# A change to a kernel

A Trainium2 kernel in raw Bass. Each change is traced through the code before it is run; then its result is given, and at the end why.

## The inputs

From the reference program:

~~~python
D_MODEL = 1024
BATCH = 1
SEQ = 256
DEPTH = 2
D_FF = 2816
RWKV_HEADS = 8
RWKV_HEAD_DIM = 64
RWKV_WIDTH = RWKV_HEADS * RWKV_HEAD_DIM
RWKV_DECAY_RANK = 32
RWKV_A_RANK = 32
RWKV_GATE_RANK = 96
MLSTM_HEADS = 4
MLSTM_HEAD_DIM = 128
MLSTM_WIDTH = MLSTM_HEADS * MLSTM_HEAD_DIM
MLSTM_CONV = 4
MLSTM_CHUNK = 128
RWKV_COLS = 3 * RWKV_WIDTH + RWKV_DECAY_RANK + RWKV_A_RANK + RWKV_GATE_RANK
MLSTM_COLS = 4 * MLSTM_WIDTH + 2 * MLSTM_HEADS
GATE_COLS = 2 * D_MODEL
N_IN = RWKV_COLS + MLSTM_COLS + GATE_COLS
RMS_EPS = 1e-6
RWKV_GN_EPS = 64e-5
MLSTM_NORM_EPS = 1e-5
L2_EPS = 1e-12
kernel_name = 'hybrid_rwkv7_mlstm_macaron_adaln'
~~~

The reference program's inputs, by name, type and shape:

~~~text
x: float32 [1, 256, 1024]
c: float32 [1, 1024]
ada_w: float32 [2, 1024, 9216]
ada_b: float32 [2, 9216]
norm_g: float32 [2, 3, 1024]
ffn_w_in: float32 [2, 2, 1024, 5632]
ffn_w_out: float32 [2, 2, 2816, 1024]
mix_w_in: float32 [2, 1024, 5800]
rwkv_mu: float32 [2, 1696]
rwkv_w0: float32 [2, 512]
rwkv_w_up: float32 [2, 32, 512]
rwkv_a0: float32 [2, 512]
rwkv_a_up: float32 [2, 32, 512]
rwkv_g_up: float32 [2, 96, 512]
rwkv_k_k: float32 [2, 512]
rwkv_k_a: float32 [2, 512]
rwkv_r_k: float32 [2, 8, 64]
rwkv_ln_g: float32 [2, 512]
rwkv_ln_b: float32 [2, 512]
mlstm_conv_w: float32 [2, 4, 1024]
mlstm_conv_b: float32 [2, 1024]
mlstm_gate_b: float32 [2, 8]
mlstm_ln_g: float32 [2, 512]
branch_w_rwkv: float32 [2, 512, 1024]
branch_w_mlstm: float32 [2, 512, 1024]
mix_w_out: float32 [2, 1024, 1024]
final_g: float32 [1024]
~~~

## The kernel

This version passes the check below. Parts that the changes do not touch are left out, as marked.

~~~python
from contextlib import ExitStack
import numpy as np
import concourse.bass as bass
from concourse import mybir
F32 = mybir.dt.float32
ALU = mybir.AluOpType
ACT = mybir.ActivationFunctionType
AXX = mybir.AxisListType.X
P = 128
D = 1024
KT = D // P
T = 256
TT = T // P
DEPTH = 2
FF = 2816
NC = FF // P
# ... lines 17 to 47 left out
UNITS = 2
# ... lines 49 to 60 left out
DECAY = float(np.exp(-0.5))
# ... lines 62 to 66 left out
R_ADA, R_NORM, ROWS_A = 0, 72, 96
RB_MU, RB_MUWA, RB_MUG, RB_W0, RB_A0, RB_KK, RB_KA, RB_RK, RB_LNG, RB_LNB = 0, 12, 13, 14, 18, 22, 26, 30, 34, 38
RB_CW, RB_CB, RB_MLG, RB_BI, RB_BF, ROWS_B = 42, 74, 82, 86, 87, 88
N_PARAM_DMAS = 20
class Steps:
    def __init__(self, name, numbers, sem):
        self.name, self.sem = name, sem
        self.known = numbers.get(name)
        self.numbers = numbers
# ... lines 76 to 85 stand in the diff
    def close(self):
        self.numbers[self.name] = self.labels
    def at(self, l, label):
        if self.known is None:
            return self.sem, 1
        return self.sem, self.known[(l, label)]
    def last(self, l=None):
        return self.sem, self.count
def trunk(nc, numbers, x_in, c_in, ada_w, ada_b, norm_g, ffn_w_in, ffn_w_out, mix_w_in, rwkv_mu, rwkv_w0,
          rwkv_w_up, rwkv_a0, rwkv_a_up, rwkv_g_up, rwkv_k_k, rwkv_k_a, rwkv_r_k, rwkv_ln_g, rwkv_ln_b,
          conv_w, conv_b, gate_b, mlstm_ln_g, branch_r, branch_m, w_out, final_g, out):
    with ExitStack() as ctx:
        def sb(name, shape):
            return ctx.enter_context(nc.sbuf_tensor(name, shape, F32))
        def sem(name):
            return ctx.enter_context(nc.semaphore(name))
        def view(flat, *shape):
            names = "abcd"[:len(shape)]
            return flat.rearrange("p (" + " ".join(names) + ") -> p " + " ".join(names),
                                  **dict(zip(names, shape)))
        x = sb("x", [P, KT, T])
        xn = sb("xn", [P, TT, D])
        hT = sb("hT", [P, KT, T])
# ... lines 109 to 113 left out
        mod = sb("mod", [P, 72])
        mod_next = sb("mod_next", [P, 16])
        gate_c = sb("gate_c", [P, KT])
# ... lines 117 to 124 stand in the diff
        rows_b = sb("rows_b", [P, P])
        par_a = sb("par_a", [P, P])
# ... lines 127 to 130 left out
        ident = sb("ident", [P, P])
        ones = sb("ones", [P, T])
# ... lines 133 to 139 left out
        eps = sb("eps", [P, 4])
        raw = sb("raw", [P, 12, T + 1])
# ... lines 142 to 152 left out
        arena = sb("arena", [P, 16128])
# ... lines 154 to 160 left out
        hid = carve(2, T)
        sil = carve(2, T)
# ... lines 163 to 192 left out
        h_s = view(xt_flat[:, 256:640], 6, 64)
        d_in, d_ex, d_neg, d_end = (view(p2_flat, 4, T)[:, n, :] for n in range(4))
# ... lines 195 to 201 stand in the diff
        branch_gates = view(arena[:, 0:1024], 2, 2, T)
        merged = view(xn[:, :, :].rearrange("p a b -> p (a b)"), KT, T)
        yn_r = xn[:, :, 0:512]
        yn_m = xn[:, :, 512:1024]
        ps = ctx.enter_context(nc.psum_tensor("ps", [P, 8, 512], F32))
        def quad(b):
            return view(ps[:, b, :], 4, P)
        def duo(b):
            return view(ps[:, b, :], 2, T)
        slot_full = [sem(f"slot_full{s}") for s in range(SLOTS)]
        slot_free = sem("slot_free")
        ada_full = [sem(f"ada_full{s}") for s in range(2)]
        first_full = [sem(f"first_full{s}") for s in range(6)]
# ... lines 215 to 217 left out
        g_full = sem("g_full")
        params_full = sem("params_full")
        stored = sem("stored")
        gu_ready = sem("gu_ready")
        sil_ready = sem("sil_ready")
        hid_ready = sem("hid_ready")
        PE = Steps("pe_done", numbers, sem("pe_done"))
        DV = Steps("dve_done", numbers, sem("dve_done"))
        AC = Steps("act_done", numbers, sem("act_done"))
        PO = Steps("pool_done", numbers, sem("pool_done"))
        def slot_of(l, use):
            return (l * USES + use) % SLOTS
        def landed(l, use):
            u = l * USES + use
            return slot_full[u % SLOTS], 16 * sum(FILL[n % USES] for n in range(u % SLOTS, u + 1, SLOTS))
        def freed(l, use):
            return slot_free, l * USES + use - SLOTS + 1
# ... lines 235 to 241 stand in the diff
        @block.sync
        def _(sp):
            def chunk(l, half, c):
                use = half * (NC + N_MIX) + c
                slot, col = slot_of(l, use), c * P
                if l or use >= SLOTS:
                    sp.wait_ge(*freed(l, use))
# ... lines 249 to 255 left out
            def ffn(l, half):
                for c in range(NC):
                    chunk(l, half, c)
            sp.dma_start(rows_c[:, :], c_in.rearrange("a (k p) -> (a k) p", p=P)).then_inc(c_full, 16)
            sp.dma_start(xn[:, :, :], x_in.rearrange("b (t p) d -> p (b t) d", p=P)).then_inc(x_full, 16)
            for u in range(2, 8):
                sp.dma_start(ada_first[:, u - 2], ada_rows(0, u // UNITS * BLOCK, u % UNITS))\
                  .then_inc(first_full[u - 2], 16)
            for l in range(DEPTH):
# ... lines 265 to 267 left out
                for b, pieces in enumerate(PROJ):
                    use = NC + b
                    slot, wide = slot_of(l, use), sum(w for _, w in pieces)
                    sp.wait_ge(*freed(l, use))
                    dst = view(ring[:, slot, 0:8 * wide], 8, wide)
# ... lines 273 to 277 left out
                for ct in range(KT):
                    use = NC + N_PROJ + ct
                    slot, cols = slot_of(l, use), slice(ct * P, ct * P + P)
                    sp.wait_ge(*freed(l, use))
# ... lines 282 to 289 left out
                for n in range(N_OUT):
                    use = NC + N_PROJ + N_MERGE + n
                    slot = slot_of(l, use)
                    sp.wait_ge(*freed(l, use))
                    sp.dma_start(view(ring[:, slot, 0:2048], 8, 256),
# ... lines 295 to 306 stand in the diff
        @block.gpsimd
        def _(po):
            def fill(tile, value, label=None):
                if PO.last(None)[1]:
                    po.wait_ge(*PO.last(None))
                po.memset(tile, value).then_inc(*PO.step(label))
            def keep(tile, op, base, pattern, cm, other, label=None):
                po.wait_ge(*PO.last(None))
                po.affine_select(out=tile, in_=tile, compare_op=op, fill=other, base=base,
                                 pattern=pattern, channel_multiplier=cm).then_inc(*PO.step(label))
# ... lines 317 to 357 left out
            for n in (2, 1):
                po.wait_ge(*PO.last(None))
                po.tensor_tensor(mask_n[:, n, :], mask_n[:, n, :], mask_n[:, n - 1, :], ALU.subtract)\
                  .then_inc(*PO.step("constants" if n == 1 else None))
            for l in range(DEPTH):
                for half in range(2):
                    for n, (layer, col) in enumerate(ada_blocks(l, half)):
                        for h in range(UNITS):
                            u = (ADA_BEFORE[l, half] + n) * UNITS + h
                            po.wait_ge(ada_done, 4 * units_summed(u - 2))
                            unit(layer, col, u)
            PO.close()
        @block.scalar
# ... lines 371 to 399 stand in the diff
                ll = slice(l, l + 1)
                params = (
                    (rows_a[R_ADA:R_ADA + 72, :], rows(ada_b[ll, :])),
                    (rows_a[R_NORM:R_NORM + 24, :], norm_g[ll, :, :].rearrange("a n (r p) -> (a n r) p", p=P)),
                    (rows_b[RB_MU:RB_MU + 12, :], rows(rwkv_mu[ll, 0:C_WA])),
                    (rows_b[RB_MUWA:RB_MUWA + 1, 0:64], rwkv_mu[ll, C_WA:C_G]),
                    (rows_b[RB_MUG:RB_MUG + 1, 0:96], rwkv_mu[ll, C_G:C_Q]),
                    (rows_b[RB_W0:RB_W0 + 4, :], rows(rwkv_w0[ll, :])),
                    (rows_b[RB_A0:RB_A0 + 4, :], rows(rwkv_a0[ll, :])),
                    (rows_b[RB_KK:RB_KK + 4, :], rows(rwkv_k_k[ll, :])),
                    (rows_b[RB_KA:RB_KA + 4, :], rows(rwkv_k_a[ll, :])),
                    (rows_b[RB_RK:RB_RK + 4, :], rwkv_r_k[ll, :, :].rearrange("a (r h) n -> (a r) (h n)", h=2)),
                    (rows_b[RB_LNG:RB_LNG + 4, :], rows(rwkv_ln_g[ll, :])),
                    (rows_b[RB_LNB:RB_LNB + 4, :], rows(rwkv_ln_b[ll, :])),
                    (rows_b[RB_CW:RB_CW + 32, :], conv_w[ll, :, :].rearrange("a w (r p) -> (a w r) p", p=P)),
                    (rows_b[RB_CB:RB_CB + 8, :], rows(conv_b[ll, :])),
                    (rows_b[RB_MLG:RB_MLG + 4, :], rows(mlstm_ln_g[ll, :])),
                    (rows_b[RB_BI:RB_BI + 1, 0:4], gate_b[ll, 0:4]),
                    (rows_b[RB_BF:RB_BF + 1, 0:4], gate_b[ll, 4:8]),
                    (up_wa[0:32, 0, :], rwkv_w_up[ll, :, :].rearrange("a r n -> (a r) n")),
                    (up_wa[32:64, 1, :], rwkv_a_up[ll, :, :].rearrange("a r n -> (a r) n")),
                    (up_g[:, :], rwkv_g_up[ll, :, :].rearrange("a r n -> (a r) n")),
                )
# ... lines 423 to 429 stand in the diff
                    act(x[:, 4 * n:4 * n + 4, t * P:t * P + P], quad(2 * t + n), ACT.Copy, f"x {t} {n}")
# ... lines 431 to 444 stand in the diff
                act(raw_wa[:, 1:T + 1], ps[0:64, 6, 0:256], ACT.Copy)
                act(raw_g[:, 1:T + 1], ps[0:96, 6, 256:512], ACT.Copy, "low rank")
# ... lines 447 to 474 left out
                ac.wait_ge(*PE.at(l, "k turned"))
                ac.wait_ge(*DV.at(l, "cols_m"))
                for h in range(NH):
                    act(wk[:, h, :], quad(5)[:, h, :], ACT.Copy, "wk" if h == 3 else None,
                        scale=cols_m[:, 16 + h:17 + h])
# ... lines 480 to 484 left out
                for g in range(2):
                    for q in range(2):
# ... lines 487 to 491 left out
                        act(aa, ps[:, 4, 256:512], ACT.Sigmoid, f"sigmoids {p}",
                            bias=par_b[:, RB_A0 + p:RB_A0 + p + 1])
                        act(sq, raw[:, 4 + p, 1:T + 1], ACT.Square, f"kk squared {p}",
                            scale=par_b[:, RB_KK + p:RB_KK + p + 1])
# ... lines 496 to 501 left out
                        for c in range(4):
                            act(d_end[:, 64 * c:64 * c + 64], cum[:, 64 * c:64 * c + 64], ACT.Exp,
                                scale=DECAY, bias=nle[:, c:c + 1])
                        act(pend[:, q, :], nle[:, :], ACT.Exp, f"decays {p}")
                        ac.wait_ge(*PE.at(l, f"turned {p} 0"))
                        act(v_tm[:, q, :, :], view(ps[:, 0, 0:256], 2, P), ACT.Copy)
                        act(az[:, 4 * q:4 * q + 4, 0:64], view(ps[:, 0, 256:512], 4, 64), ACT.Copy, f"turned {p} 0")
                        ac.wait_ge(*PE.at(l, f"turned {p} 1"))
# ... lines 510 to 513 left out
                    def copy(label, dst, bank):
                        for n in range(2):
                            ac.wait_ge(*PE.at(l, f"{label} {g} {n}"))
# ... lines 517 to 528 left out
                act(stat[:, 1, :], stat[:, 1, :], ACT.Sqrt, "r deviation", scale=1.0 / 64, bias=eps[:, 1:2])
                for ct in range(KT):
                    ac.wait_ge(*PE.at(l, f"gates {ct}"))
# ... lines 532 to 555 stand in the diff
            V = nc.vector
            def link(l, ins, label=None):
                ins.then_inc(*DV.step(label))
                dv.wait_ge(*DV.last(l))
            def free(ins, label=None):
                ins.then_inc(*DV.step(label))
            def ada_unit(u, sums, stage, full):
                dv.wait_ge(*full)
                dst = ada_acc[:, u // UNITS % 2, :]
                for k in range(4):
                    n, kk_ = 4 * sums + k, 4 * (u % UNITS) + k
                    if kk_ == 0:
                        V.tensor_scalar(dst, stage[:, 0, :], cond[:, 0:1], None, ALU.mult).then_inc(ada_done, 1)
                    else:
                        dv.wait_ge(ada_done, n)
                        V.scalar_tensor_tensor(dst, stage[:, k, :], cond[:, kk_:kk_ + 1], dst,
                                               ALU.mult, ALU.add).then_inc(ada_done, 1)
            def ada_block(u, sums, place, label):
                dv.wait_ge(ada_done, 4 * (sums + 1))
                link(None, V.transpose(ada_turn[:, :], ada_acc[:, u // UNITS % 2, :]))
                free(V.tensor_reduce(ada_red[:, place, :], view(ada_turn[:, :], 16, 32), AXX, ALU.add), label)
            def ada_of_chunk(l, half, c):
                for n in units_of_chunk(l, half, c):
                    u = ADA_BEFORE[l, half] * UNITS + n
                    ada_unit(u, units_summed(u) - 1, ada_stage[:, u % 2], unit_landed(u))
                    if n % UNITS:
                        ada_block(u, units_summed(u) - 1, n // UNITS, f"ada {half} {n // UNITS}")
            def factors(l, name, gate, shift, factor, gain_rows):
                if gate is not None:
                    free(V.tensor_scalar(gate_c[:, :], mod[:, gate:gate + 8], factor, factor, ALU.mult, ALU.add),
# ... lines 586 to 606 stand in the diff
                    dv.wait_ge(*PE.at(l, f"Y {name} {b}"))
# ... lines 608 to 616 stand in the diff
                    V.tensor_tensor(hid[:, c % 2, :], sil[:, c % 2, :], ps[:, 4 + c % 2, 256:512], ALU.mult)\
                     .then_inc(hid_ready, 1)
                    ada_of_chunk(l, half, c)
                    if c == NC - 3:
                        dv.wait_ge(*PE.at(l, f"ada {half}"))
                        if half == 0:
                            link(l, V.tensor_tensor(mod[:, 16:40], ps[:, 7, 0:24], par_a[:, R_ADA + 16:R_ADA + 40],
                                                    ALU.add), "ada 0 read")
                            factors(l, "half 0", 16, 24, 0.5, R_NORM + 8)
                        else:
                            last = l + 1 == DEPTH
# ... lines 628 to 637 stand in the diff
                link(l, V.tensor_copy(par_b[:, 0:ROWS_B], ps[:, 7, 256:256 + ROWS_B]), label)
# ... lines 639 to 644 stand in the diff
            def head_norm(l, y4, groups, size, name):
                mean, var = stat[:, 0, 0:groups], stat[:, 1, 0:groups]
# ... lines 647 to 659 left out
                link(l, V.reciprocal(var, var))
# ... lines 661 to 667 stand in the diff
                    ada_block(u, sums, u // UNITS, f"ada {u // UNITS}")
# ... lines 669 to 695 stand in the diff
                dv.wait_ge(*AC.at(l, "low rank"))
                shift(raw_wa[:, 1:T + 1], raw_wa[:, 0:T], par_b[0:64, RB_MUWA:RB_MUWA + 1], low_wa[:, :], None,
# ... lines 698 to 740 left out
                scale = float(P) ** -0.5
# ... lines 742 to 767 left out
                for g in range(2):
# ... lines 769 to 814 left out
                    def grow(label, n):
                        dv.wait_ge(*PE.at(l, f"{label} {g} {n}"))
# ... lines 817 to 854 left out
                for p in range(4):
                    scratch = y_tmp[:, p % 2, :]
                    dv.wait_ge(*PE.at(l, f"y turned {p // 2}"))
# ... lines 858 to 863 left out
                for ct in range(KT):
# ... lines 865 to 867 left out
                    link(l, V.tensor_tensor(sg, sg, duo(6 + ct % 2), ALU.mult), f"merged {ct}")
# ... lines 869 to 890 stand in the diff
            def mm(out_, lhsT, rhs, start=True, stop=True, **kw):
                return nc.tensor.matmul(out_, lhsT, rhs, start=start, stop=stop, **kw)
# ... lines 893 to 906 stand in the diff
                red = ada_red[:, first:first + blocks, :].rearrange("p a (b c) -> p (a b) c", c=4)
                for b in range(4):
                    last = mm(ps[32 * b:32 * b + 32, bank, at:at + 4 * blocks], spread[:, :], red[:, :, b])
                last.then_inc(*PE.step(label))
            def params(label):
                turn(ps[:, 7, 128:128 + ROWS_A], rows_a[0:ROWS_A, :])
                turn(ps[:, 7, 256:256 + ROWS_B], rows_b[0:ROWS_B, :]).then_inc(*PE.step(label))
            def ffn(l, half, name, before):
                use0 = half * (NC + N_MIX)
                n0 = (2 * l + half) * NC
                def up(c):
                    w = view(ring[:, slot_of(l, use0 + c), 0:2048], 8, 2, P)
# ... lines 919 to 927 stand in the diff
                    last.then_inc(gu_ready, 1)
                def down(c):
                    w = view(ring[:, slot_of(l, use0 + c), 2048:3072], 8, P)
                    pe.wait_ge(hid_ready, n0 + c + 1)
                    for k in range(KT):
                        last = mm(duo(k // 2)[:, k % 2, :], w[:, k, :], hid[:, c % 2, :],
                                  start=(c == 0 and k % 2 == 0), stop=(c == NC - 1), skip_group_check=True)
                        if c == NC - 1 and k % 2:
                            last.then_inc(*PE.step(f"Y {name} {k // 2}"))
                    if c < NC - 1:
                        last.then_inc(slot_free, 1)
                up(0)
                up(1)
                down(0)
                for c in range(1, NC):
                    if c == NC - 3:
                        last_block = len(ada_blocks(l, half)) - 1 if half else 5
                        pe.wait_ge(*DV.at(l, f"ada {half} {last_block}"))
                        ada_columns(7, 0, 0, last_block + 1, f"ada {half}")
                    if c == NC - 2 and half and l + 1 < DEPTH:
# ... lines 948 to 953 stand in the diff
            pe.wait_ge(c_full, 16)
            pe.wait_ge(*PO.at(None, "ident"))
            turn(ps[:, 4, 0:8], rows_c[:, :]).then_inc(*PE.step("c columns"))
            pe.wait_ge(x_full, 16)
            pe.wait_ge(*PO.at(None, "spread"))
            for t in range(TT):
                for k in range(KT):
# ... lines 961 to 987 stand in the diff
                    use = NC + b
# ... lines 989 to 991 left out
                def product(out_, w, cols, tokens=None, after=False):
                    for k in range(KT):
                        if after:
                            hT_ready(l, "half 0", k)
                        if tokens is None:
                            last = mm(out_, w[:, k, cols], hT[:, k, :], start=(k == 0), stop=(k == KT - 1))
                        else:
                            last = mm(out_, hT[:, k, tokens], w[:, k, cols], start=(k == 0), stop=(k == KT - 1))
                        if k == 0 and owed[0]:
# ... lines 1001 to 1020 stand in the diff
                for i in range(8):
# ... lines 1022 to 1028 stand in the diff
                    if i % 2:
                        last.then_inc(*PE.step(f"qk {i // 2}"))
                for half in range(2):
                    for t in range(TT):
                        if half == 0:
                            pe.wait_ge(*AC.at(l, f"proj {4 + t}"))
# ... lines 1035 to 1060 left out
                for h in range(NH):
                    last = mm(duo(2 + h // 2)[:, h % 2, :], head_rows(h), R[:, nm, :])
                    if h == 0:
                        last.then_inc(slot_free, 1)
# ... lines 1065 to 1077 left out
                last.then_inc(*PE.step("k turned"))
# ... lines 1079 to 1091 left out
                for i in range(8):
                    c, h = divmod(i, NH)
                    dst = ps[:, i // 2, (i % 2) * 256:(i % 2) * 256 + 129]
# ... lines 1095 to 1111 left out
                for g in range(2):
# ... lines 1113 to 1203 left out
                    for i, q, t, hh in instances:
                        for c, cc in chunks(i, t, 0, 3):
                            at = 64 * (q + 2 * (c // 2))
                            dst = ps[hh, 4 + c % 2, at:at + 64]
# ... lines 1208 to 1243 left out
                pe.wait_ge(*DV.at(l, "r normed"))
                for b in range(2):
# ... lines 1246 to 1248 left out
                    last.then_inc(*PE.step(f"y turned {b}"))
# ... lines 1250 to 1270 left out
                for d in range(KT):
# ... lines 1272 to 1275 left out
                    for k in range(KT):
# ... lines 1277 to 1280 left out
                        if k == 0 and owed[0]:
                            last.then_inc(slot_free, 1)
                            owed[0] = False
# ... lines 1284 to 1301 stand in the diff
        "rwkv_ln_b", "mlstm_conv_w", "mlstm_conv_b", "mlstm_gate_b", "mlstm_ln_g", "branch_w_rwkv",
        "branch_w_mlstm", "mix_w_out", "final_g"]
# ... lines 1304 to 1316 left out
~~~

## The check

Each version is built for the chip and then run in the instruction-level simulator with its race detector on. The run must end, and the outputs must be finite and agree with the reference within bounds. A version can fail by a data race, a semaphore race, a deadlock, NaN or inf, wrong values, a read of memory that it has not written, or a refusal by the build. The simulator fills memory that was never written with NaN and refuses most reads of bytes that still belong to an earlier tile.

## Change 1, to the kernel above

~~~diff
--- before.py
+++ after.py
@@ -76,10 +76,10 @@
         self.count = 0
         self.layer = None
         self.labels = {}
-    def step(self, label=None):
+    def step(self, label=None, layer=None):
         self.count += 1
         if label is not None:
-            key = (self.layer, label)
+            key = (self.layer if layer is None else layer, label)
             assert key not in self.labels, key
             self.labels[key] = self.count
         return self.sem, 1
@@ -117,8 +117,9 @@
         shift_c = sb("shift_c", [P, KT])
         scale_c = sb("scale_c", [P, KT])
         cond = sb("cond", [P, KT])
+        final_c = sb("final_c", [P, KT])
+        ahead_c = sb("ahead_c", [P, 2])
         rs = sb("rs", [P, T])
-        ss = sb("ss", [P, 2 * TT])
         rstd = sb("rstd", [P, TT])
         rows_c = sb("rows_c", [8, P])
         rows_a = sb("rows_a", [P, P])
@@ -195,7 +196,8 @@
         sw, aa, cum, cum_x = (view(p2t_flat, 4, T)[:, n, :] for n in range(4))
         kk, sq, bb_, kp = (view(xt_flat, 4, T)[:, n, :] for n in range(4))
         ada_first = view(arena[:, 2048:2048 + 6 * 4 * BLOCK], 6, 4, BLOCK)
-        final_row = arena[:, 4096:4096 + D]
+        final_diag = view(arena[:, 4096:4096 + D], KT, P)
+        scaled = view(arena[:, 13312:13312 + KT * (T + 1)], KT, T + 1)
         shift_tmp = view(xn[:, 0, 0:512], 2, T)
         y_tmp = view(arena[:, 1024:1536], 2, T)
         head_sq = arena[:, 12288:13312]
@@ -235,7 +237,7 @@
         def ada_rows(l, col, n):
             return ada_w[l, n * 512:n * 512 + 512, col:col + BLOCK].rearrange("(k p) n -> p k n", p=P)
         def units_summed(u):
-            return u + 1 - 4 if u >= 8 else 2
+            return u - 1 if u >= 8 else 2
         def unit_landed(u):
             return ada_full[u % 2], 16 * (u // 2 + 1 - 3 if u >= 8 else 1)
         block = ctx.enter_context(nc.Block())
@@ -295,12 +297,9 @@
                                  w_out[ll, :, n * 256:n * 256 + 256].rearrange("a (k p) n -> p (a k) n", p=P))\
                       .then_inc(slot_full[slot], 16)
                 ffn(l, 1)
-            sp.wait_ge(*DV.at(DEPTH - 1, "x mixer 3"))
-            sp.dma_start(final_row, final_g.rearrange("(a n) -> a n", a=1).broadcast_to([P, D]))\
-              .then_inc(g_full, 16)
             for t in range(TT):
                 for n in range(2):
-                    sp.wait_ge(*DV.at("end", f"out {t} {n}"))
+                    sp.wait_ge(*(AC if n else DV).at("end", f"out {t} {n}"))
                     sp.dma_start(out[0, t * P:t * P + P, n * 512:n * 512 + 512], xn[:, t, n * 512:n * 512 + 512])\
                       .then_inc(stored, 16)
             sp.wait_ge(stored, TT * 2 * 16)
@@ -371,29 +370,39 @@
         def _(ac):
             def act(out_, in_, func, label=None, **kw):
                 nc.scalar.activation(out_, in_, func, **kw).then_inc(*AC.step(label))
-            def squares(l, name):
-                for b in range(4):
-                    ac.wait_ge(*DV.at(l, f"x {name} {b}"))
+            def scaled_ahead(l, name):
+                for k in range(KT):
+                    if k % 2 == 0:
+                        ac.wait_ge(*DV.at(l, f"x {name} {k // 2}"))
+                    act(scaled[:, k, 0:T], x[:, k, :], ACT.Identity, f"scaled {name} {k}", scale=scale_c[:, k:k + 1])
+                for b in (2, 3):
                     act(hT[:, 2 * b:2 * b + 2, :], x[:, 2 * b:2 * b + 2, :], ACT.Square, f"squares {name} {b}")
+                nc.scalar.preload_act_table_set("natural_log_exp_and_others")
             def modulated(l, name):
                 ac.wait_ge(*PE.at(l, f"sum {name}"))
                 act(rs[:, :], ps[:, 6, 0:T], ACT.Ln, scale=1.0 / D, bias=eps[:, 0:1])
                 ac.wait_ge(*AC.last())
                 act(rs[:, :], rs[:, :], ACT.Exp, f"rs {name}", scale=-0.5)
                 for k in (0, 1, 2, 4, 6):
-                    ac.wait_ge(*DV.at(l, f"scaled {name} {k // 2}"))
+                    ac.wait_ge(*DV.at(l, f"normed {name} {max(k, k // 2 * 2 + (k > 1))}"))
                     act(hT[:, k, :], hT[:, k, :], ACT.Identity, f"hT {name} {k}",
                         scale=scale_c[:, k:k + 1], bias=shift_c[:, k:k + 1])
-            def ffn(l, half):
+            def ffn(l, half, before):
+                nc.scalar.preload_act_table(ACT.Silu)
                 for c in range(NC):
                     n = (2 * l + half) * NC + c
+                    if c == 0 and before[1] != "start":
+                        ac.wait_ge(*DV.at(l, f"ahead {before[1]}"))
+                        nc.scalar.activation(sil[:, 0, :], sil[:, 0, :], ACT.Silu, bias=ahead_c[:, 0:1])\
+                          .then_inc(sil_ready, 1)
+                        continue
                     ac.wait_ge(gu_ready, n + 1)
                     if n >= 2:
                         ac.wait_ge(hid_ready, n - 1)
                     nc.scalar.activation(sil[:, c % 2, :], ps[:, 4 + c % 2, 0:256], ACT.Silu).then_inc(sil_ready, 1)
             ac.wait_ge(*PE.at(None, "c columns"))
             act(cond[:, :], ps[:, 4, 0:8], ACT.Silu, "cond")
-            ac.wait_ge(*PO.at(None, "rows_b"))
+            nc.scalar.preload_act_table_set("natural_log_exp_and_others")
             def params_of(l):
                 def rows(src):
                     return src.rearrange("a (r p) -> (a r) p", p=P)
@@ -423,7 +432,6 @@
                 assert len(params) == N_PARAM_DMAS
                 for dst, src in params:
                     ac.dma_start(dst, src).then_inc(params_full, 16)
-            params_of(0)
             for t in range(TT):
                 for n in range(2):
                     ac.wait_ge(*PE.at(None, f"x turned {t} {n}"))
@@ -431,14 +439,16 @@
             ac.wait_ge(*AC.last())
             for b in range(4):
                 act(hT[:, 2 * b:2 * b + 2, :], x[:, 2 * b:2 * b + 2, :], ACT.Square, f"squares start {b}")
+            ac.wait_ge(*PO.at(None, "rows_b"))
+            params_of(0)
             modulated(None, "start")
             for l in range(DEPTH):
                 AC.layer = l
-                ffn(l, 0)
+                ffn(l, 0, (l - 1, "half 1") if l else (None, "start"))
                 ac.wait_ge(*PO.at(None, "constants"))
-                squares(l, "half 0")
+                scaled_ahead(l, "half 0")
                 modulated(l, "half 0")
-                for b in range(6):
+                for b in range(1, 6):
                     ac.wait_ge(*PE.at(l, f"proj {b}"))
                     act(raw[:, 2 * b:2 * b + 2, 1:T + 1], duo(b), ACT.Copy, f"proj {b}")
                 ac.wait_ge(*PE.at(l, "low rank"))
@@ -532,24 +542,29 @@
                     if ct >= 2:
                         ac.wait_ge(*DV.at(l, f"merge {ct - 2}"))
                     act(branch_gates[:, ct % 2], duo(4 + ct % 2), ACT.Sigmoid, f"gates {ct}")
-                squares(l, "mixer")
+                scaled_ahead(l, "mixer")
                 modulated(l, "mixer")
                 if l + 1 < DEPTH:
                     ac.wait_ge(*PE.at(l - 1 if l else None, "params next"))
                     ac.wait_ge(*PE.at(l, "g 1"))
                     params_of(l + 1)
-                ffn(l, 1)
+                else:
+                    ac.dma_start(rows_c[:, :], final_g.rearrange("(k p) -> k p", p=P)).then_inc(g_full, 16)
+                ffn(l, 1, (l, "mixer"))
                 if l + 1 < DEPTH:
-                    squares(l, "half 1")
+                    scaled_ahead(l, "half 1")
                     modulated(l, "half 1")
             AC.layer = "end"
+            nc.scalar.preload_act_table(ACT.Sqrt)
+            for b in range(4):
+                ac.wait_ge(*DV.at(DEPTH - 1, f"x half 1 {b}"))
+                act(hT[:, 2 * b:2 * b + 2, :], x[:, 2 * b:2 * b + 2, :], ACT.Square, f"squares {b}")
+            ac.wait_ge(*PE.at("end", "sum"))
+            act(rstd[:, :], ps[:, 0, 0:TT], ACT.Sqrt, "root", scale=1.0 / D, bias=eps[:, 0:1])
+            ac.wait_ge(*DV.at("end", "rstd"))
             for t in range(TT):
-                for n in range(2):
-                    ac.wait_ge(*PE.at("end", f"x turned {t} {n}"))
-                    act(arena[:, 5120 + 512 * (2 * t + n):5632 + 512 * (2 * t + n)], ps[:, 4 + 2 * t + n, :], ACT.Square, f"squares {t} {n}",
-                        accum_out=ss[:, 2 * t + n:2 * t + n + 1])
-            ac.wait_ge(*DV.at("end", "summed"))
-            act(rstd[:, :], rstd[:, :], ACT.Sqrt, "root", scale=1.0 / D, bias=eps[:, 0:1])
+                ac.wait_ge(*PE.at("end", f"x turned {t} 1"))
+                act(xn[:, t, 512:1024], ps[:, 5 + 2 * t, :], ACT.Identity, f"out {t} 1", scale=rstd[:, t:t + 1])
             AC.close()
         @block.vector
         def _(dv):
@@ -586,21 +601,36 @@
                          f"gate {name}")
                 if shift is not None:
                     free(V.tensor_copy(shift_c[:, :], mod[:, shift:shift + 8]))
+                    free(V.tensor_copy(scaled[:, :, T], mod[:, shift:shift + 8]))
                     free(V.scalar_tensor_tensor(scale_c[:, :], mod[:, shift + 8:shift + 16], 1.0,
                                                 par_a[:, gain_rows:gain_rows + 8], ALU.add, ALU.mult),
                          f"factors {name}")
             def modulated(l, name):
                 dv.wait_ge(*AC.at(l, f"rs {name}"))
-                for b in range(4):
-                    two = slice(2 * b, 2 * b + 2)
+                for k in range(2):
+                    free(V.tensor_tensor(hT[:, k, :], x[:, k, :], rs[:, :], ALU.mult), f"normed {name} {k}")
+                for b in range(1, 4):
+                    two, k = slice(2 * b, 2 * b + 2), 2 * b + 1
                     free(V.tensor_tensor(hT[:, two, :], x[:, two, :],
                                          rs[:, :].unsqueeze(1).broadcast_to([P, 2, T]), ALU.mult),
-                         f"scaled {name} {b}")
-                    if b:
-                        k = 2 * b + 1
-                        dv.wait_ge(*DV.last())
-                        free(V.tensor_scalar(hT[:, k, :], hT[:, k, :], scale_c[:, k:k + 1], shift_c[:, k:k + 1],
-                                             ALU.mult, ALU.add), f"hT {name} {k}")
+                         f"normed {name} {k}")
+                    dv.wait_ge(*DV.last())
+                    free(V.tensor_scalar(hT[:, k, :], hT[:, k, :], scale_c[:, k:k + 1], shift_c[:, k:k + 1],
+                                         ALU.mult, ALU.add), f"hT {name} {k}")
+            def squares(l, name):
+                for b in range(2):
+                    two = slice(2 * b, 2 * b + 2)
+                    dv.wait_ge(*DV.at(l, f"x {name} {b}"))
+                    free(V.tensor_tensor(hT[:, two, :], x[:, two, :], x[:, two, :], ALU.mult))
+                dv.wait_ge(*DV.last())
+                for b in range(1, 4):
+                    if b > 1:
+                        dv.wait_ge(*AC.at(l, f"squares {name} {b}"))
+                    link(l, V.tensor_tensor(hT[:, 0:2, :], hT[:, 0:2, :], hT[:, 2 * b:2 * b + 2, :], ALU.add),
+                         f"squares {name}" if b == 3 else None)
+            def ahead(l, name, n, bank, dst, label=None):
+                free(V.tensor_copy(ahead_c[:, n:n + 1], ps[:, bank, T:T + 1]))
+                free(V.tensor_tensor(dst, ps[:, bank, 0:T], rs[:, :], ALU.mult), label)
             def residual(l, name):
                 dv.wait_ge(*DV.at(l, f"gate {name}"))
                 for b in range(4):
@@ -608,9 +638,19 @@
                     for k in (2 * b, 2 * b + 1):
                         free(V.scalar_tensor_tensor(x[:, k, :], duo(b)[:, k % 2, :], gate_c[:, k:k + 1], x[:, k, :],
                                                     ALU.mult, ALU.add), f"x {name} {b}" if k % 2 else None)
-            def ffn(l, half):
+            def ffn(l, half, before):
                 for c in range(NC):
                     n = (2 * l + half) * NC + c
+                    if c == 0 and before[1] != "start":
+                        dv.wait_ge(gu_ready, n + 1)
+                        ahead(*before, 0, 4, sil[:, 0, :], f"ahead {before[1]}")
+                        ahead(*before, 1, 7, hid[:, 0, :])
+                        dv.wait_ge(*DV.last())
+                        dv.wait_ge(sil_ready, n + 1)
+                        V.scalar_tensor_tensor(hid[:, 0, :], hid[:, 0, :], ahead_c[:, 1:2], sil[:, 0, :],
+                                               ALU.add, ALU.mult).then_inc(hid_ready, 1)
+                        ada_of_chunk(l, half, c)
+                        continue
                     dv.wait_ge(sil_ready, n + 1)
                     if c >= 2:
                         dv.wait_ge(slot_free, l * USES + half * (NC + N_MIX) + c - 1)
@@ -628,10 +668,20 @@
                             link(l, V.tensor_tensor(mod[:, 64:72], ps[:, 7, 0:8], par_a[:, R_ADA + 64:R_ADA + 72],
                                                     ALU.add), "ada 1 read" if last else None)
                             factors(l, "half 1", 64, None, 0.5, None)
+                            if last:
+                                dv.wait_ge(*PE.at(l, "final column"))
+                                link(l, V.tensor_copy(final_c[:, :], ps[:, 7, 128:136]))
+                                free(V.tensor_tensor(final_diag, ident[:, :].unsqueeze(1).broadcast_to([P, KT, P]),
+                                                     final_c[:, :].unsqueeze(2).broadcast_to([P, KT, P]),
+                                                     ALU.mult), "final diagonals")
                             if not last:
                                 free(V.tensor_copy(mod_next[:, :], ps[:, 7, 8:24]), "ada 1 read")
                                 params(l, "params next")
                                 first_factors(l, mod_next[:, :], "half 1")
+                    if half == 0 and c == NC - 1:
+                        dv.wait_ge(*PE.at(l, "ada 2"))
+                        link(l, V.tensor_tensor(mod[:, 40:64], ps[:, 7, 0:24], par_a[:, R_ADA + 40:R_ADA + 64],
+                                                ALU.add), "ada 2 read")
             def params(l, label):
                 dv.wait_ge(*PE.at(l, label))
                 free(V.tensor_copy(par_a[:, 0:ROWS_A], ps[:, 7, 128:128 + ROWS_A]))
@@ -639,6 +689,7 @@
                 free(V.tensor_scalar(one_m_ka[:, :], par_b[:, RB_KA:RB_KA + 4], -1.0, 1.0, ALU.mult, ALU.add))
             def first_factors(l, sums, name):
                 free(V.tensor_tensor(shift_c[:, :], sums[:, 0:8], par_a[:, R_ADA:R_ADA + 8], ALU.add))
+                free(V.tensor_tensor(scaled[:, :, T], sums[:, 0:8], par_a[:, R_ADA:R_ADA + 8], ALU.add))
                 link(l, V.tensor_tensor(scale_c[:, :], sums[:, 8:16], par_a[:, R_ADA + 8:R_ADA + 16], ALU.add))
                 link(l, V.scalar_tensor_tensor(scale_c[:, :], scale_c[:, :], 1.0, par_a[:, R_NORM:R_NORM + 8],
                                                ALU.add, ALU.mult), f"factors {name}")
@@ -661,7 +712,8 @@
                 link(l, V.tensor_tensor(y4, y4, per_head(var), ALU.mult), name + " normed")
             dv.wait_ge(*AC.at(None, "cond"))
             for u, stage, full in ((0, ada_stage[:, 0], ada_full[0]), (1, ada_stage[:, 1], ada_full[1]),
-                                   (4, ada_first[:, 2], first_full[2]), (5, ada_first[:, 3], first_full[3])):
+                                   (4, ada_first[:, 2], first_full[2]), (5, ada_first[:, 3], first_full[3]),
+                                   (6, ada_first[:, 4], first_full[4]), (7, ada_first[:, 5], first_full[5])):
                 sums = u if u < 2 else u - 2
                 ada_unit(u, sums, stage, (full, 16))
                 if u % UNITS:
@@ -669,27 +721,34 @@
             link(None, V.memset(stat[:, :, :], 0.0))
             params(None, "params next")
             dv.wait_ge(*PE.at(None, "ada"))
-            for n in range(4):
-                free(V.tensor_copy(mod_next[:, 4 * n:4 * n + 4], ps[:, 5 - n % 2, 4 * (n // 2):4 * (n // 2) + 4]))
+            free(V.tensor_copy(mod_next[:, 0:4], ps[:, 5, 0:4]))
+            free(V.tensor_copy(mod_next[:, 4:8], ps[:, 4, 16:20]))
+            free(V.tensor_copy(mod_next[:, 8:16], ps[:, 5, 8:16]))
             dv.wait_ge(*DV.last())
             first_factors(None, mod_next[:, :], "start")
             modulated(None, "start")
             for l in range(DEPTH):
                 DV.layer = l
-                ffn(l, 0)
+                ffn(l, 0, (l - 1, "half 1") if l else (None, "start"))
                 residual(l, "half 0")
+                squares(l, "half 0")
                 modulated(l, "half 0")
                 dv.wait_ge(*PO.at(None, "constants"))
-                dv.wait_ge(*PE.at(l, "ada 2"))
-                link(l, V.tensor_tensor(mod[:, 40:64], ps[:, 7, 256:280], par_a[:, R_ADA + 40:R_ADA + 64],
-                                        ALU.add), "ada 2 read")
+                dv.wait_ge(*PE.at(l, "proj 0"))
+                for i, bank in ((0, 4), (1, 7)):
+                    ahead(l, "half 0", i, bank, raw[:, i, 1:T + 1])
+                dv.wait_ge(*DV.last())
+                for i in range(2):
+                    free(V.tensor_scalar(raw[:, i, 1:T + 1], raw[:, i, 1:T + 1], ahead_c[:, i:i + 1], None, ALU.add),
+                         f"proj 0" if i else None)
+                dv.wait_ge(*DV.last())
                 free(V.memset(v_aug[:, :, :, 128:129], 1.0))
                 link(l, V.memset(conv_in[:, :, 0:3], 0.0))
                 def shift(cur, prev, mu, dst, label, scratch):
                     link(l, V.tensor_tensor(scratch, prev, cur, ALU.subtract))
                     link(l, V.scalar_tensor_tensor(dst, scratch, mu, cur, ALU.mult, ALU.add), label)
                 for i in range(12):
-                    if i % 2 == 0:
+                    if i > 1 and i % 2 == 0:
                         dv.wait_ge(*AC.at(l, f"proj {i // 2}"))
                     shift(raw[:, i, 1:T + 1], raw[:, i, 0:T], par_b[:, RB_MU + i:RB_MU + i + 1],
                           raw[:, i, 1:T + 1], f"shifted {i}", shift_tmp[:, i % 2, :])
@@ -869,22 +928,20 @@
                     link(l, V.tensor_tensor(merged[:, ct, :], sg[:, 0, :], sg[:, 1, :], ALU.add), f"merge {ct}")
                 factors(l, "mixer", 40, 48, 1.0, R_NORM + 16)
                 residual(l, "mixer")
+                squares(l, "mixer")
                 modulated(l, "mixer")
-                ffn(l, 1)
+                ffn(l, 1, (l, "mixer"))
                 residual(l, "half 1")
                 if l + 1 < DEPTH:
+                    squares(l, "half 1")
                     modulated(l, "half 1")
             DV.layer = "end"
-            dv.wait_ge(*AC.at("end", f"squares {TT - 1} 1"))
-            free(V.tensor_tensor(rstd[:, :], ss[:, 0::2], ss[:, 1::2], ALU.add), "summed")
             dv.wait_ge(*AC.at("end", "root"))
-            link("end", V.reciprocal(rstd[:, :], rstd[:, :]))
-            dv.wait_ge(g_full, 16)
+            link("end", V.reciprocal(rstd[:, :], rstd[:, :]), "rstd")
             for t in range(TT):
-                for n in range(2):
-                    cols = slice(n * 512, n * 512 + 512)
-                    free(V.scalar_tensor_tensor(xn[:, t, cols], ps[:, 4 + 2 * t + n, :], rstd[:, t:t + 1],
-                                                final_row[:, cols], ALU.mult, ALU.mult), f"out {t} {n}")
+                dv.wait_ge(*PE.at("end", f"x turned {t} 0"))
+                free(V.tensor_scalar(xn[:, t, 0:512], ps[:, 4 + 2 * t, :], rstd[:, t:t + 1], None, ALU.mult),
+                     f"out {t} 0")
             DV.close()
         @block.tensor
         def _(pe):
@@ -893,14 +950,28 @@
             def turn(out_, in_):
                 n = in_.shape[0]
                 return nc.tensor.transpose(out_, in_, ident[0:n, 0:n])
-            def sum_squares(l, name, owed=False):
+            def first_squares():
                 for k in range(KT):
                     if k % 2 == 0:
-                        pe.wait_ge(*AC.at(l, f"squares {name} {k // 2}"))
+                        pe.wait_ge(*AC.at(None, f"squares start {k // 2}"))
                     last = mm(ps[:, 6, 0:T], ones[:, 0:P], hT[:, k, :], start=(k == 0), stop=(k == KT - 1))
-                    if k == 0 and owed:
-                        last.then_inc(slot_free, 1)
-                last.then_inc(*PE.step(f"sum {name}"))
+                last.then_inc(*PE.step("sum start"))
+            def ahead(l, name, w0, w1):
+                pe.wait_ge(*DV.at(l, f"factors {name}"))
+                for n, w in enumerate((w0, w1)):
+                    for k in range(KT):
+                        if n == 0:
+                            pe.wait_ge(*AC.at(l, f"scaled {name} {k}"))
+                        if n and k == KT // 2:
+                            pe.wait_ge(*DV.at(l, f"squares {name}"))
+                            for j in range(2):
+                                last = mm(ps[:, 6, 0:T], ones[:, 0:P], hT[:, j, :], start=(j == 0), stop=(j == 1))
+                            last.then_inc(*PE.step(f"sum {name}", l))
+                        last = mm(ps[:, (4, 7)[n], 0:T + 1], w(k), scaled[:, k, :], start=(k == 0),
+                                  stop=(k == KT - 1))
+                        if n == k == 0:
+                            last.then_inc(slot_free, 1)
+                return last
             def hT_ready(l, name, k):
                 pe.wait_ge(*(AC if k in (0, 1, 2, 4, 6) else DV).at(l, f"hT {name} {k}"))
             def ada_columns(bank, at, first, blocks, label):
@@ -919,9 +990,12 @@
                     pe.wait_ge(*landed(l, use0 + c))
                     if n0 + c >= 2:
                         pe.wait_ge(hid_ready, n0 + c - 1)
+                    if c == 0 and before[1] != "start":
+                        ahead(*before, lambda k: w[:, k, 0, :], lambda k: w[:, k, 1, :]).then_inc(gu_ready, 1)
+                        return
                     for g in range(2):
                         for k in range(KT):
-                            if c == 0 and g == 0:
+                            if c == (before[1] != "start") and g == 0:
                                 hT_ready(*before, k)
                             last = mm(duo(4 + c % 2)[:, g, :], w[:, k, g, :], hT[:, k, :], start=(k == 0),
                                       stop=(k == KT - 1))
@@ -948,6 +1022,14 @@
                         pe.wait_ge(params_full, 16 * N_PARAM_DMAS * (l + 2))
                         pe.wait_ge(*DV.at(l, "ada 1 read"))
                         params("params next")
+                    if c == NC - 2 and half and l + 1 == DEPTH:
+                        pe.wait_ge(g_full, 16)
+                        pe.wait_ge(*DV.at(l, "ada 1 read"))
+                        turn(ps[:, 7, 128:136], rows_c[:, :]).then_inc(*PE.step("final column"))
+                    if c == NC - 1 and half == 0:
+                        pe.wait_ge(*DV.at(l, "ada 0 11"))
+                        pe.wait_ge(*DV.at(l, "ada 0 read"))
+                        ada_columns(7, 0, 6, 6, "ada 2")
                     if c + 1 < NC:
                         up(c + 1)
                     down(c)
@@ -961,27 +1043,24 @@
                     last = turn(quad(2 * t + k // 4)[:, k % 4, :], xn[:, t, k * P:k * P + P])
                     if k % 4 == 3:
                         last.then_inc(*PE.step(f"x turned {t} {k // 4}"))
+            first_squares()
             pe.wait_ge(*AC.at(None, "cond"))
-            for n in range(2):
-                for h in range(2):
-                    pe.wait_ge(first_full[4 * n + h], 16)
-                for i in range(4):
-                    for k in range(KT):
-                        stage = ada_first[:, 4 * n + k // 4, k % 4, :]
-                        last = mm(ps[:, 4, 4 * n + i:4 * n + i + 1], stage[:, i * P:i * P + P], cond[:, k:k + 1],
-                                  start=(n == i == k == 0), stop=(k == KT - 1), skip_group_check=True)
-                if n == 0:
-                    pe.wait_ge(params_full, 16 * N_PARAM_DMAS)
-                    params("params next")
-                    pe.wait_ge(*AC.at(None, "x 1 1"))
-                    sum_squares(None, "start")
-            pe.wait_ge(*DV.at(None, "ada 2"))
-            for n in range(2):
-                ada_columns(5, 4 * n, 2 * n, 1, f"ada {n}" if n == 0 else "ada")
+            for h in range(2):
+                pe.wait_ge(first_full[h], 16)
+            for i in range(4):
+                for k in range(KT):
+                    stage = ada_first[:, k // 4, k % 4, :]
+                    last = mm(ps[:, 4, 16 + i:17 + i], stage[:, i * P:i * P + P], cond[:, k:k + 1],
+                              start=(i == k == 0), stop=(k == KT - 1), skip_group_check=True)
+            pe.wait_ge(params_full, 16 * N_PARAM_DMAS)
+            params("params next")
+            pe.wait_ge(*DV.at(None, "ada 0"))
+            ada_columns(5, 0, 0, 1, "ada 0")
+            pe.wait_ge(*DV.at(None, "ada 3"))
+            ada_columns(5, 8, 2, 2, "ada")
             for l in range(DEPTH):
                 PE.layer = l
                 ffn(l, 0, "half 0", (l - 1, "half 1") if l else (None, "start"))
-                sum_squares(l, "half 0", True)
                 pe.wait_ge(*PO.at(None, "constants"))
                 owed = [False]
                 def block_of(b):
@@ -1001,20 +1080,22 @@
                             last.then_inc(slot_free, 1)
                             owed[0] = False
                     return last
-                pe.wait_ge(*DV.at(l, "ada 0 11"))
-                ada_columns(7, 256, 6, 6, "ada 2")
+                pe.wait_ge(*DV.at(l, "ada 2 read"))
                 for b in range(4):
                     w = block_of(b)
-                    for n in range(3):
+                    if b == 0:
+                        ahead(l, "half 0", lambda k: w[:, k, 0:P], lambda k: w[:, k, P:2 * P])\
+                            .then_inc(*PE.step("proj 0"))
+                    for n in range(2 * (b == 0), 3):
                         i = 3 * b + n
-                        last = product(duo(i // 2)[:, i % 2, :], w, slice(n * P, n * P + P), after=i == 0)
+                        last = product(duo(i // 2)[:, i % 2, :], w, slice(n * P, n * P + P), after=i == 2)
                         if i % 2:
                             last.then_inc(*PE.step(f"proj {i // 2}"))
                     owed[0] = True
-                pe.wait_ge(*DV.at(l, "ada 2 read"))
                 w = block_of(4)
                 product(ps[0:64, 6, 0:256], w, slice(0, 64))
                 product(ps[0:96, 6, 256:512], w, slice(64, 160)).then_inc(*PE.step("low rank"))
+                pe.wait_ge(*DV.at(l, "proj 0"))
                 product(ps[0:4, 7, 0:256], w, slice(160, 164))
                 product(ps[0:4, 7, 256:512], w, slice(164, 168)).then_inc(*PE.step("i f"))
                 at = 168
@@ -1022,7 +1103,7 @@
                     if i in (1, 4, 7):
                         owed[0] = True
                         w, at = block_of({1: 5, 4: 6, 7: 7}[i]), 0
-                    if i % 2 == 0:
+                    if i % 2 == 0 and i:
                         pe.wait_ge(*AC.at(l, f"proj {i // 2}"))
                     last = product(duo(i // 2)[:, i % 2, :], w, slice(at, at + P))
                     at += P
@@ -1284,18 +1365,22 @@
                     if d % 2:
                         last.then_inc(*PE.step(f"Y mixer {d // 2}"))
                         owed[0] = True
-                sum_squares(l, "mixer", True)
                 ffn(l, 1, "half 1", (l, "mixer"))
-                if l + 1 < DEPTH:
-                    sum_squares(l, "half 1", True)
             PE.layer = "end"
+            pe.wait_ge(*DV.at(DEPTH - 1, "final diagonals"))
             for b in range(4):
                 pe.wait_ge(*DV.at(DEPTH - 1, f"x half 1 {b}"))
                 for k in (2 * b, 2 * b + 1):
                     for t in range(TT):
-                        last = turn(quad(4 + 2 * t + k // 4)[:, k % 4, :], x[:, k, t * P:t * P + P])
+                        last = mm(quad(4 + 2 * t + k // 4)[:, k % 4, :], x[:, k, t * P:t * P + P], final_diag[:, k, :])
                         if k % 4 == 3:
                             last.then_inc(*PE.step(f"x turned {t} {k // 4}"))
+                pe.wait_ge(*AC.at("end", f"squares {b}"))
+                for k in (2 * b, 2 * b + 1):
+                    for t in range(TT):
+                        last = mm(ps[:, 0, t:t + 1], hT[:, k, t * P:t * P + P], ones[:, 0:1],
+                                  start=(k == t == 0), stop=(k == KT - 1), skip_group_check=True)
+            last.then_inc(*PE.step("sum"))
             PE.close()
 _INS = ["x", "c", "ada_w", "ada_b", "norm_g", "ffn_w_in", "ffn_w_out", "mix_w_in", "rwkv_mu", "rwkv_w0",
         "rwkv_w_up", "rwkv_a0", "rwkv_a_up", "rwkv_g_up", "rwkv_k_k", "rwkv_k_a", "rwkv_r_k", "rwkv_ln_g",
~~~

### Trace

1. Hunks in order.
- `step` gains a `layer` argument.
- `final_c` and `ahead_c` are added and `ss` goes. `final_diag` is arena 4096:5120. `scaled` is arena 13312:15368 (8*257 columns).
- `units_summed` becomes `u - 1`.
- SP drops the final gain load, and half of the output waits turn to AC.
- AC: `scaled_ahead`, new `normed` labels, an ffn with chunk 0 by hand, later `params_of(0)`, proj from 1, a g_full DMA into `rows_c`, and a new ending.
- DV: `scaled[:, :, T]` writes, split `modulated`, `squares`, `ahead`, chunk 0 by hand, final diagonals, "ada 2 read" moved into ffn, units 6 and 7, and proj 0 into `raw`.
- PE: `first_squares`, `ahead` on banks 4, 7 and 6, a new preamble, "ada 2" at chunk NC-1, proj 0 through `ahead`, and an end with `final_diag` and bank 0 sums.

2. Unit counts. DV now sums u = 0, 1, 4, 5, 6, 7, then 8 onward. At u = 8 the count after summing is 7, and `u - 1` is 7. In the preamble `sums = u - 2` gives 5 for u = 7. PE turns `ada_first[:, 0]` and `[:, 1]` (units 2 and 3, block 1) into bank 4 columns 16:20. `ada_columns(5, 8, 2, 2)` puts blocks 2 and 3 at bank 5 columns 8:16. The three copies into `mod_next` match these places.

3. Arena. `view(ada_turn[:, :], 16, 32)` and `n * 512` point to BLOCK = 512, so `ada_first[:, 5]` is arena 12288:14336 and overlaps `scaled`. Does `first_factors` write column T there too early? The writer is DV, which has waited on `first_full[5]` and summed unit 7 earlier, and PE now reads only `[0]` and `[1]`. Closed. The full map of arena (lines 154 to 192) is left out.

4. `squares`. DV writes hT[0:4], AC squares hT[4:8], and DV folds everything into hT[0:2], waiting on AC `squares {name} 2` and `3`. PE sums j = 0, 1 after DV `squares {name}`. AC takes Ln after PE `sum {name}`, whose key uses `l` of `before`; for layer 1 half 0 that is (0, "sum half 1"), the key AC waits for.

5. `modulated`. AC waits for k = 0, 1, 2, 4, 6 give normed 0, 1, 3, 5, 7, and DV makes exactly these labels. DV does k = 3, 5, 7 itself after `DV.last()`. No disagreement.

6. Chunk 0 of an ffn with `before` not start. PE `up(0)` runs `ahead` into banks 4 and 7 at 0:257, then gu_ready. DV waits `gu_ready`, copies column 256, and multiplies by `rs`. AC waits on "ahead ..." and applies Silu. DV waits `sil_ready`, then increments hid_ready. PE's `up(2)` is the next writer of bank 4 and waits for `hid_ready` n0+1, which covers DV's chunk 0 reads. Here the reuse of bank 4 is ordered. `up(1)` takes the hT waits, since `c == (before[1] != "start")` holds for c = 1.

7. slot_free. The last slot of each stretch was freed at the first `sum_squares` matmul, and is now freed at `n == k == 0` in `ahead`. That is one increment per use as before, and matmuls complete in order by the Trainium skill's TensorE page.

8. "ada 2". PE at c = NC-1 waits DV "ada 0 11" and "ada 0 read", then writes bank 7 columns 0:24. DV reads after its last hid, which needs only `up(NC-1)`, issued a trip earlier. No cycle. "final column": PE at c = NC-2 needs DV's "ada 1 read", and DV then waits for it; `down(NC-3)` needs only the hid already produced. No cycle there either.

9. Mixer, proj 0. PE waits "ada 2 read", then `ahead(l, "half 0", ...)` writes bank 4 and bank 7 at 0:257 and steps "proj 0". DV reads both banks after `modulated(l, "half 0")`:
`for i, bank in ((0, 4), (1, 7)): ahead(l, "half 0", i, bank, raw[:, i, 1:T + 1])`.
Which PE writes come next to those banks, and do they wait for DV?

10. Bank 7 first. `pe.wait_ge(*DV.at(l, "proj 0"))` stands before `product(ps[0:4, 7, 0:256], ...)`. Bank 7 is guarded.

11. Bank 4. The loop writes `duo(i // 2)[:, i % 2, :]`. Block 0 does i = 2 (bank 1). Block 1 does i = 3, 4, 5 (banks 1, 2, 2). Block 2 does i = 6, 7, 8 (banks 3, 3, 4). Block 3 does i = 9, 10, 11 (banks 4, 5, 5). So i = 8 overwrites bank 4 columns 0:256, the columns that DV's `ps[:, bank, 0:T]` reads. The only wait on DV "proj 0" is after block 4's low rank products, later in PE's queue.

12. Does another wait order i = 8 after DV's read? At i = 2, `after=True` gives hT_ready for each k; the DV ones are hT 3, 5, 7. These steps precede DV's bank 4 read in DV's program, since the read follows `modulated`, the "constants" wait and the "proj 0" wait. For i = 3 to 8 `after` is False. `block_of` (lines 989 to 991 partly left out) needs the ring slot, whose SP loads wait on `slot_free`, and PE itself increments that in this stretch. AC's proj 1 to 3 are not waited for in this loop, and they do not depend on DV's reads. So no printed line orders DV's bank 4 reads before PE's write.

13. Effect. DV might usually finish during the six products before i = 8, but nothing enforces that. The Trainium skill's PSUM page says that a TensorE write and a VectorE access to one bank and quadrant must be guarded by semaphore. The pair is unordered in layer 0 as well as layer 1.

14. The remaining places. `first_squares` reads `ones` with PE having waited only for "ident" and "spread", since AC's "rows_b" wait now comes after the squares. Whether `ones` is filled before "spread" lies in lines 317 to 357, left out; this is at most one more race.
At the end, `final_diag` has diagonal final_c, so x times it gives the scaled transpose. Bank 0 columns t share one start at k = t = 0; column 1 finds its bits clear and overwrites. Bank 0's earlier reader is residual b = 0, which PE waits for. `rstd` goes AC, DV, AC with waits each way. `final_c` is linked before use.

15. Weighing. Values and counts agree and no cycle appears. The fault met first on printed lines is bank 4: PE's i = 8 product against DV's `ahead` read in the layer 0 mixer. The forecast is that the race detector reports a data race there; the `ones` read could be reported sooner, in the same class.

Verdict before the run: it fails with a data race (chance of passing: 9 in 100).

### Result

The version failed with a data race.

~~~text
PsumBankConflict: PSUM bank conflict (core 0): PE WRITE(ps) and the earlier DVE READ(ps) both use PSUM bank 4, partitions 0-31, and nothing orders them: the earlier instruction is DVE instruction #220 and engine PE is only synchronized with DVE instructions through #218.
Prior Instruction I-2243 : DVE TensorTensor out=[dt.float32@raw_set+1:[[3084, 128], [1, 256]]] in=[dt.float32@ps_set+2048:[[4096, 128], [1, 256]], dt.float32@rs_set:[[256, 128], [1, 256]]] op=AluOpType.mult  update:S[dve_done]++1
Current Instruction I-5047 :  PE Matmult out=[dt.float32@ps_set+2048:[[4096, 128], [1, 256]]] in=[dt.float32@hT_set:[[2048, 128], [1, 256]], dt.float32@ring_set+256:[[12288, 128], [1, 128]]] start_tensor_calc=True stop_tensor_calc=False tile_size=(128, 128) tile_position=(0, 0) 
  Fi
~~~

## Trying a fix

Steps 11 and 12 found this. Prior I-2243 is DVE's bank 4 multiply by `rs` into `raw`, #220; current I-5047 is PE's i = 8 product, synchronized through #218 only. A repair must put the "proj 0" wait before i = 8; the message's tail is cut.

~~~diff
--- before.py
+++ after.py
@@ -1089,4 +1089,6 @@
                     for n in range(2 * (b == 0), 3):
                         i = 3 * b + n
+                        if i == 8:
+                            pe.wait_ge(*DV.at(l, "proj 0"))
                         last = product(duo(i // 2)[:, i % 2, :], w, slice(n * P, n * P + P), after=i == 2)
                         if i % 2:
~~~

DV steps "proj 0" after both `ahead` reads, so the wait orders bank 4 in both layers; the later wait still guards bank 7. No cycle appears: that step needs PE "proj 0", already issued, and `rs`, not AC's later projections. No count changes. The remaining risk is a fault hidden later in the run, above all an overlap of `scaled` with left-out arena views or wrong values; the other printed bank handovers look ordered. Chance of passing: 77 in 100.

The patched version passed the check.

The pass confirms that this one wait closes the race under the check, with the later steps clean too; the patched version was not run on a chip. It cures the fault and orders more than the pair needs: i = 8 now also waits for the bank 7 reads and both adds. "must put the "proj 0" wait" is too strong: a label on the bank 4 multiply would do. The later wait before the bank 7 product is then redundant, since the new wait on the same step stands earlier in PE's queue.

## Why change 1 failed

By the Trainium skill's PSUM page, two engines on one bank and quadrant need a semaphore between them, and the next matmul write has to be ordered after the earlier reader's completion.

Before the change AC evacuated proj 0 from bank 0, DV did not read bank 4 here, and PE waited on AC `proj {i // 2}` before reusing bank 0.

On a chip nothing orders the pair, so overlap or overwriting before the read is possible and wrong data could result, though timing may hide it.

The trace in hindsight. The forecast was right, by the real cause: steps 11 and 12 decide the case, and they hold.

Recounted: `scaled` is 8*257 = 2056 columns, 13312:15368; `ada_first[:, 5]` is 12288:14336; `sums` for u = 7 is 5, for u = 8 it is 6, and the count after u = 8 is 7, which is `u - 1`.

Step 8's "needs only `up(NC-1)`" omits DV's `slot_free` wait. For c = NC-1 it counts through `down(NC-3)`, which is earlier in PE's queue, so there is still no cycle.

Step 14's doubt on `ones` rested on left-out lines. The patched version leaves those waits as they were and passes, so the check found no race there. Step 3's arena map and step 12's `block_of` also rested on left-out lines.

Step 3 is wrong that `n * 512` points to BLOCK: in `ada_rows` it is a range of rows, four times 128, while BLOCK is the column width. The view of `ada_turn` as 16 * 32 does support 512.

To carry over. When an evacuation moves to another engine or another PSUM bank, list the later accesses of the other engines to that bank and quadrant in queue order, and check that the new reader is ordered, directly or through another engine, before the first one of each engine. A wait that stands only before a later write to another bank does not do it.
